# A change to a kernel

A Trainium2 kernel in Tile for eight cores. Each change is traced through the code before it is run; then its result is given, and at the end why.

## The inputs

From the reference program:

~~~python
D_MODEL = 1024
BATCH = 1
SEQ = 512
DEPTH = 1
CHUNK = 64
PLE_DIM = 256
D_FF = 2816
EPS = 1e-6
HG_HEADS = 8
HG_DK = 128
HG_DV = D_MODEL // HG_HEADS
HG_KDIM = HG_HEADS * HG_DK
HG_VDIM = HG_HEADS * HG_DV
HG_BLOCK = 16
M_DINNER = 2 * D_MODEL
M_HEADDIM = 64
M_HEADS = M_DINNER // M_HEADDIM
M_STATE = 128
M_GROUPS = 4
M_CONV = 4
M_CONV_DIM = M_DINNER + 2 * M_GROUPS * M_STATE
N_BRANCH = 2
kernel_name = 'hgrn2_mamba2_gated_macaron_block'
_first_inputs = setup_float32
_narrow_inputs = setup_float32
~~~

The reference program's inputs, by name, type and shape, before any split over the cores:

~~~text
x: bfloat16 [1, 512, 1024]
p: bfloat16 [1, 1, 512, 256]
ffn1_norm: bfloat16 [1, 1024]
ffn1_w13: bfloat16 [1, 1024, 5632]
ffn1_w2: bfloat16 [1, 2816, 1024]
mix_norm: bfloat16 [1, 1024]
w_in: bfloat16 [1, 1024, 11296]
conv_w: bfloat16 [1, 4, 3072]
conv_b: bfloat16 [1, 3072]
dt_bias: bfloat16 [1, 32]
a_log: bfloat16 [1, 32]
d_skip: bfloat16 [1, 32]
ssm_norm: bfloat16 [1, 2048]
hg_lb: bfloat16 [2, 1024]
hg_norm: bfloat16 [1, 1024]
w_hg_out: bfloat16 [1, 1024, 1024]
w_ssm_out: bfloat16 [1, 2048, 1024]
w_out: bfloat16 [1, 1024, 1024]
ffn2_norm: bfloat16 [1, 1024]
ffn2_w13: bfloat16 [1, 1024, 5632]
ffn2_w2: bfloat16 [1, 2816, 1024]
ple_norm: bfloat16 [1, 1024]
w_ple_gate: bfloat16 [1, 1024, 1024]
w_ple_proj: bfloat16 [1, 256, 1024]
final_norm: bfloat16 [1024]
~~~

## The kernel

This version passes the check below.

~~~python
import concourse.bass as bass
from concourse import mybir
A = mybir.ActivationFunctionType
O = mybir.AluOpType
BF = mybir.dt.bfloat16
F32 = mybir.dt.float32
F16 = mybir.dt.float16
AX = ("core_a", "core_b", "hbm")
P = 128
T = 512
NH = 2
TH = T // NH
OW = TH // 8
NC_H = TH // P
NB = TH // 32
EPS = 1e-6
FSZ = (128, 128, 96)
def input_shard_spec():
    return {
        "ffn1_w2": (None, AX, None),
        "ffn2_w2": (None, AX, None),
        "dt_bias": (None, AX),
        "a_log": (None, AX),
        "d_skip": (None, AX),
        "hg_lb": (None, AX),
        "hg_norm": (None, AX),
    }
CQ, CF, CG, CI, CDT, CX, CB, CC, CZ, CGA, CGB, CW = 0, 128, 256, 384, 512, 544, 800, 928, 1056, 1312, 1440, 1568
def kernel(tc, ins, outs):
    nc = tc.nc
    with (
        tc.sbuf_pool(name="w", bufs=1) as wp,
        tc.sbuf_pool(name="work", bufs=1) as wk,
        tc.psum_pool(name="ps", bufs=4) as pp,
    ):
        build(tc, nc, ins, outs, wp, wk, pp)
def build(tc, nc, ins, outs, wp, wk, pp):
    V, S, G, PE, SY = nc.vector, nc.scalar, nc.gpsimd, nc.tensor, nc.sync
    def psum(name, dt=F32, tag="p", bufs=4):
        return pp.tile([P, 512 if dt == F32 else 1024], dt, name=name, tag=tag, bufs=bufs)
    def psum_l(name):
        return psum(name, tag="l")
    def const(shape, dt, name, tag=None):
        return wp.tile(shape, dt, name=name, tag=tag or name)
    def work(shape, dt, name, tag=None, bufs=1):
        return wk.tile(shape, dt, name=name, tag=tag or name, bufs=bufs)
    def bc(ap, axis, shape):
        return ap.unsqueeze(axis).broadcast_to(shape)
    def after(inst, *deps, sync=False):
        for d in deps:
            tc.add_manual_dep(inst.ins, d.ins.name, mybir.DependencyInfo(
                mybir.DependencyClass.Sync if sync else mybir.DependencyClass.NoSync, mybir.DependencyReason.DATA), reason="order")
        return inst
    phases = {}
    marks = {}
    def phase(i, inst):
        prev = [k for k in phases if k < i]
        if prev:
            after(inst, *phases[max(prev)])
        phases.setdefault(i, []).append(inst)
        return inst
    paced = []
    hold = []
    def ld(out, in_):
        d = SY.dma_start(out=out, in_=in_)
        if len(paced) >= 3:
            after(d, paced[-3], sync=True)
        if hold and hold[-1][1]:
            after(d, hold[-1][0], sync=True)
            hold[-1][1] -= 1
        paced.append(d)
        return d
    ident = const([P, P], BF, "ident")
    ones = const([P, P], BF, "ones")
    V.memset(ones[:], 1.0)
    G.affine_select(out=ident[:], in_=ones[:], compare_op=O.is_equal, fill=0.0, base=0, pattern=[[-1, P]], channel_multiplier=1)
    warm = psum("warm")
    def keep_warm(n):
        for i in range(n):
            PE.matmul(warm[:, 0:P], ones[:], ones[:], start=True, stop=True)
    keep_warm(75)
    pid = SY.partition_id()
    gidx = pid // 2
    x, p = ins["x"], ins["p"]
    xt = const([P, 4, 1024], BF, "xt")
    pr1 = const([16, P], BF, "pr1")
    n1 = const([P, 8, T], BF, "n1")
    wf1 = const([P, 8, 704], BF, "wf1", "wslotA")
    wf1b = const([P, 3, 1024], BF, "wf1b")
    xs = x[0].rearrange("(i p) d -> p i d", p=P)
    def plain(out, in_):
        return SY.dma_start(out=out, in_=in_)
    def ld_w13(dst, src, k0, k1, f=plain):
        w = src[0].rearrange("(k p) n -> p k n", p=P)
        f(dst[:, k0:k1, 0:352], w[:, k0:k1, bass.ds(pid * 352, 352)])
        f(dst[:, k0:k1, 352:704], w[:, k0:k1, bass.ds(pid * 352 + 2816, 352)])
    def ld_w2(dst, src, f=plain):
        f(dst[:, 0:2, :], src[0, 0:256, :].rearrange("(m p) n -> p m n", p=P))
        f(dst[0:96, 2, :], src[0, 256:352, :])
    S.dma_start(out=xt[:, 0, :], in_=xs[:, 0, :])
    S.dma_start(out=xt[:, 1, :], in_=xs[:, 1, :])
    S.dma_start(out=pr1[0:8, :], in_=ins["ffn1_norm"][0].rearrange("(a b) -> a b", b=P))
    S.dma_start(out=pr1[8:16, :], in_=ins["mix_norm"][0].rearrange("(a b) -> a b", b=P))
    ld_w13(wf1, ins["ffn1_w13"], 0, 4)
    ld_w13(wf1, ins["ffn1_w13"], 4, 8)
    ld_w2(wf1b, ins["ffn1_w2"])
    SY.dma_start(out=xt[:, 2, :], in_=xs[:, 2, :])
    SY.dma_start(out=xt[:, 3, :], in_=xs[:, 3, :])
    xo = const([NH * OW, 1024], BF, "xo")
    po = const([NH * OW, 256], BF, "po")
    for h in range(NH):
        SY.dma_start(out=xo[h * OW:(h + 1) * OW, :], in_=x[0, bass.ds(pid * OW + h * TH, OW), :])
    win = const([P, 8, CW], BF, "win", "wslotB")
    wv = ins["w_in"][0].rearrange("(k p) n -> p k n", p=P)
    def ld_in(dst, width, off):
        return SY.dma_start(out=win[:, :, dst:dst + width], in_=wv[:, :, bass.ds(off, width)])
    ld_in(CI, 128, pid * 128 + 2048)
    ld_in(CDT, 4, pid * 4 + 9216)
    ld_in(CF, 128, pid * 128 + 1024)
    ld_in(CQ, 128, pid * 128)
    ld_in(CB, 128, gidx * 128 + 8192)
    ld_in(CC, 128, gidx * 128 + 8704)
    ld_in(CX, 256, pid * 256 + 6144)
    for h in range(NH):
        SY.dma_start(out=po[h * OW:(h + 1) * OW, :], in_=p[0, 0, bass.ds(pid * OW + h * TH, OW), :])
    NR = 79
    pr = const([NR, P], BF, "pr")
    def rows(r, n, src, eng=SY):
        eng.dma_start(out=pr[r:r + n, :], in_=src)
    for r, nm in ((0, "ffn1_norm"), (8, "mix_norm"), (16, "ffn2_norm"), (24, "ple_norm")):
        rows(r, 8, ins[nm][0].rearrange("(a b) -> a b", b=P), G)
    rows(32, 8, ins["final_norm"].rearrange("(a b) -> a b", b=P), G)
    rows(40, 16, ins["ssm_norm"][0].rearrange("(a b) -> a b", b=P), G)
    rows(56, 1, ins["hg_norm"][:, :], G)
    rows(57, 2, ins["hg_lb"][:, :], G)
    cw = ins["conv_w"][0]
    for j in range(4):
        rows(59 + 2 * j, 2, cw[j, bass.ds(pid * 256, 256)].rearrange("(a b) -> a b", b=P))
    rows(67, 4, cw[:, bass.ds(gidx * 128 + 2048, 128)])
    rows(71, 4, cw[:, bass.ds(gidx * 128 + 2560, 128)])
    rows(75, 2, ins["conv_b"][0, bass.ds(pid * 256, 256)].rearrange("(a b) -> a b", b=P))
    rows(77, 1, ins["conv_b"][:, bass.ds(gidx * 128 + 2048, 128)])
    rows(78, 1, ins["conv_b"][:, bass.ds(gidx * 128 + 2560, 128)])
    small = const([P, 3, 4], BF, "small")
    for i, nm in enumerate(("dt_bias", "a_log", "d_skip")):
        G.dma_start(out=small[:, i, :], in_=ins[nm][0].partition_broadcast(P))
    def ld_full(name, src, kt, tag=None):
        t = const([P, kt, 1024], BF, name, tag)
        for k in range(kt):
            ld(t[:, k, :], src[k * P:(k + 1) * P, :])
        return t
    tri = const([P, P], BF, "tri")
    tri16 = const([P, P], F16, "tri16")
    low16 = const([P, P], F16, "low16")
    one16 = const([P, P], F16, "one16")
    bmask = const([P, P], BF, "bmask")
    smask = const([P, NB, 32], F32, "smask")
    G.affine_select(out=tri[:], in_=ones[:], compare_op=O.is_ge, fill=0.0, base=0, pattern=[[1, P]], channel_multiplier=-1)
    V.tensor_copy(tri16[:], tri[:])
    V.memset(one16[:], 1.0)
    V.tensor_scalar(low16[:], tri[:], -1.0, 1.0, O.mult, O.add)
    G.affine_select(out=bmask[:].rearrange("p (b t) -> p b t", t=32), in_=tri[:].rearrange("p (b t) -> p b t", t=32),
                    compare_op=O.is_ge, fill=0.0, base=0, pattern=[[-32, 4], [0, 32]], channel_multiplier=1)
    V.memset(smask[:], 1.0)
    V.memset(smask[:, :, 0:1], 0.0)
    g1T = const([P, 16], F32, "g1T")
    t_ = psum("g1ps")
    PE.matmul(t_[:, 0:16], pr1[:], ident[0:16, 0:16], start=True, stop=True)
    V.tensor_copy(g1T[:, 0:8], t_[:, 0:8])
    V.tensor_scalar(g1T[:, 8:16], t_[:, 8:16], 0.375, None, O.mult)
    rc1 = [const([P, 8, 8, OW], BF, f"rc1_{h}") for h in range(NH)]
    na1 = [const([P, 8, 8, OW], BF, f"na1_{h}") for h in range(NH)]
    r3y = [const([P, 8, 2, OW], BF, f"r3y_{h}") for h in range(NH)]
    r3o = [const([P, 8, 3, OW], BF, f"r3o_{h}") for h in range(NH)]
    na2 = rc1
    rc2 = na1
    fin = [b[:].rearrange("p r j t -> p r (j t)").rearrange("p r (a d) -> p r a d", a=2) for b in rc1]
    bufs = rc1 + na1 + r3y + r3o
    with tc.collective(replica_groups=[list(range(8))], shared_outs=[b[:] for b in bufs], sems=7 * NH) as cc:
        sems = iter(cc.sems)
        def gather(dst, src, whole=None):
            s = next(sems)
            inc = cc.remote_dma_broadcast_einops(dst[:], src, remote_sem=s, repeat="R p a b -> S p R a b")
            cc.wait_inc(s, inc, acquire=[(dst if whole is None else whole)[:]])
        def alltoall(dst, src):
            s = next(sems)
            inc = cc.remote_dma_broadcast_einops(dst[:], src, remote_sem=s, rearrange="R p S a b -> S p R a b")
            cc.wait_inc(s, inc, acquire=[dst[:]])
        I32 = mybir.dt.int32
        RS = 0.375
        def rsqrt_from_sum(ss_ps, n, inv_d, name, tags=None):
            tags = tags or [name + t for t in ("_hx", "_y0", "_a", "_y1")]
            hx = work([P, n], F32, name + "_hx", tags[0])
            V.tensor_scalar(hx[:], ss_ps, inv_d, EPS, O.mult, O.add)
            y0 = work([P, n], F32, name + "_y0", tags[1])
            V.tensor_scalar(y0[:].bitcast(I32), hx[:].bitcast(I32), -0.5, float(0x5F3759DF), O.mult, O.add)
            a = work([P, n], F32, name + "_a", tags[2])
            V.tensor_tensor(a[:], y0[:], y0[:], O.mult)
            V.tensor_tensor(a[:], a[:], hx[:], O.mult)
            V.scalar_tensor_tensor(a[:], a[:], -10.0 / 3, a[:], O.add, O.mult)
            y = work([P, n], F32, name + "_y", tags[3])
            V.scalar_tensor_tensor(y[:], a[:], 5.0, y0[:], O.add, O.mult)
            return y
        def own_norm(h_t, gain, name, perm=False, tag="p"):
            sq = work([P, 8, OW], BF, "on_sq")
            V.tensor_tensor(sq[:], h_t[:], h_t[:], O.mult)
            yield
            ps = psum("on_ps", tag=tag)
            for k in range(8):
                PE.matmul(ps[:, 0:OW], ones[:], sq[:, k, :], start=(k == 0), stop=(k == 7))
            hg = work([P, 8, OW], F32, "on_hg")
            G.tensor_tensor(hg[:], h_t[:], bc(gain, 2, [P, 8, OW]), O.mult)
            r = rsqrt_from_sum(ps[:, 0:OW], OW, 1.0 / 1024, "on")
            out = work([P, 8, OW], BF, "on_out", bufs=2)
            if perm:
                V.tensor_tensor(out[:].rearrange("p (a c) t -> p c a t", a=2), hg[:].rearrange("p (c a) t -> p c a t", a=2),
                                r[:].unsqueeze(1).unsqueeze(1).broadcast_to([P, 4, 2, OW]), O.mult)
            else:
                marks["norm", name] = V.tensor_tensor(out[:], hg[:], bc(r[:], 1, [P, 8, OW]), O.mult)
            return out
        def ffn(h, mov, w13, w2, dst, ph):
            hid = work([P, 3, TH], BF, "hid", bufs=2)
            for m, sz in enumerate(FSZ):
                ps = psum_l("ffn_ps")
                for j in range(2):
                    for k in range(8):
                        c = j * 352 + m * P
                        PE.matmul(ps[0:sz, j * TH:(j + 1) * TH], w13[:, k, c:c + sz], mov(k), start=(k == 0), stop=(k == 7))
                    if j == 0:
                        yield
                sg = work([P, TH], BF, "ffn_sg", bufs=2)
                phase(ph, S.activation(sg[0:sz, :], ps[0:sz, 0:TH], A.Silu))
                marks["hid", ph, h, m] = V.tensor_tensor(hid[0:sz, m, :], ps[0:sz, TH:2 * TH], sg[0:sz, :], O.mult)
                yield
            pk = work([P, 8, 8, OW], BF, f"pk{h}")
            pss = {}
            def w2mm(j2, jj, ms):
                if j2 not in pss:
                    pss[j2] = psum("w2_ps")
                j = 2 * j2 + jj
                for m in ms:
                    sz = FSZ[m]
                    PE.matmul(pss[j2][:, jj * TH:(jj + 1) * TH], w2[0:sz, m, j * P:(j + 1) * P], hid[0:sz, m, :], start=(m == 0), stop=(m == 2))
            for j2 in range(3):
                w2mm(j2, 0, (0, 1))
            for j2 in range(4):
                w2mm(j2, 0, (2,) if j2 < 3 else (0, 1, 2))
                w2mm(j2, 1, (0, 1, 2))
                o_ = pk[:, :, 2 * j2:2 * j2 + 2, :].rearrange("p s j t -> p j s t")
                i_ = pss[j2][:].rearrange("p (j s t) -> p j s t", j=2, s=8)
                if j2 == 3:
                    V.tensor_copy(o_[:, 0], i_[:, 0])
                    marks["pk", ph, h] = S.copy(o_[:, 1], i_[:, 1])
                elif j2 % 2:
                    S.copy(o_, i_)
                else:
                    V.tensor_copy(o_, i_)
                if j2 < 3:
                    yield
            alltoall(dst, pk[:])
            yield
        def reduce8(src):
            ps = psum("red_ps")
            for r in range(8):
                PE.matmul(ps[:, 0:8 * OW], ident[:], src[:, r, :, :].rearrange("p j t -> p (j t)"), start=(r == 0), stop=(r == 7))
            return ps[:, 0:8 * OW].rearrange("p (j t) -> p j t", j=8)
        with tc.manual_schedule(engines={mybir.EngineType.PE, mybir.EngineType.Activation}):
            ss1 = const([P, 4], F32, "ss1")
            gmix = g1T[:, 8:16]
            def start_norm(i0):
                xns = [work([P, 1024], BF, "xn", "pk0" if i % 2 else "xn") for i in (i0, i0 + 1)]
                junk = work([P, 1024], BF, "junk", "pk1")
                S.activation(junk[:], xt[:, i0, :], A.Square, accum_out=ss1[:, i0:i0 + 1])
                V.tensor_tensor_reduce(xns[1][:], xt[:, i0 + 1, :], xt[:, i0 + 1, :], 1.0, 0.0, O.mult, O.add, ss1[:, i0 + 1:i0 + 2])
                r1 = rsqrt_from_sum(ss1[:, i0:i0 + 2], 2, 1.0 / 1024, "st")
                for i in (i0, i0 + 1):
                    V.tensor_scalar(xns[i - i0][:], xt[:, i, :], r1[:, i - i0:i - i0 + 1], RS, O.mult, O.mult)
                return xns
            def start_T(i, xn):
                tp = psum("xT_ps", BF)
                for k in range(8):
                    PE.transpose(tp[:, k * P:(k + 1) * P], xn[:, k * P:(k + 1) * P], ident[:])
                return tp
            def start_evac(i, tp, k0, k1):
                return V.tensor_tensor(n1[:, k0:k1, i * P:(i + 1) * P], tp[:, k0 * P:k1 * P].rearrange("p (k t) -> p k t", k=k1 - k0), bc(g1T[:, k0:k1], 2, [P, k1 - k0, P]), O.mult)
            def adv(g, n=1):
                for _ in range(n):
                    next(g, None)
            with tc.manual_schedule(engines={mybir.EngineType.DVE}):
                xa = start_norm(0)
                tps = []
                for i in range(2):
                    tps.append(start_T(i, xa[i]))
                    keep_warm(8 + 8 * i)
                for k in (0, 4):
                    for i in range(2):
                        start_evac(i, tps[i], k, k + 4)
                xb = start_norm(2)
            def ffn1(h):
                return ffn(h, lambda k: n1[:, k, h * TH:(h + 1) * TH], wf1, wf1b, rc1[h], 0)
            F10 = ffn1(0)
            adv(F10, 5)
            start_evac(2, start_T(2, xb[0]), 0, 8)
            adv(F10)
            start_evac(3, start_T(3, xb[1]), 0, 8)
            adv(F10, 9)
            xoT = const([P, 8, NH * OW], BF, "xoT")
            tp = psum("xo_ps", BF)
            for k in range(8):
                PE.transpose(tp[:, k * 64:(k + 1) * 64], xo[:, k * P:(k + 1) * P], ident[0:64, 0:64])
            V.tensor_copy(xoT[:], tp[:, 0:512].rearrange("p (k t) -> p k t", k=8))
            hgS = [None]
            ssS = [None]
            h1 = [const([P, 8, OW], F32, f"h1_{h}") for h in range(NH)]
            h2 = [const([P, 8, OW], F32, f"h2_{h}") for h in range(NH)]
            h3 = h1
            def norm1(h):
                ps = reduce8(rc1[h])
                V.scalar_tensor_tensor(h1[h][:], ps, 0.5, xoT[:, :, h * OW:(h + 1) * OW], O.mult, O.add)
                n = yield from own_norm(h1[h], gmix, "a")
                gather(na1[h], n[:])
                yield
            def mm8(ps, col, h):
                for k in range(8):
                    PE.matmul(ps, win[:, k, col:col + P], na1[h][:, :, k, :], start=(k == 0), stop=(k == 7))
            def mixer(h):
                sndy = work([P, 8, 2, OW], BF, "sndy")
                sndo = work([P, 8, 3, OW], BF, "sndo")
                ph = 4 * h
                def st(ap):
                    return ap.rearrange("p (s t) -> p s t", s=8)
                nt = work([P, 8, 8, OW], BF, "nt", tag="pk0")
                marks["nt", h] = V.tensor_copy(nt[:].rearrange("p k r t -> p r k t"), na1[h][:])
                yield
                fq_ps = psum("fq_ps")
                mm8(fq_ps[:, 0:TH], CF, h)
                mm8(fq_ps[:, TH:2 * TH], CQ, h)
                th = work([P, TH], F32, "th")
                phase(ph + 1, S.activation(th[:], fq_ps[:, 0:TH], A.Tanh, scale=0.5))
                f = work([P, TH], F32, "f")
                V.tensor_scalar(f[:], th[:], c1, c0, O.mult, O.add)
                kk = work([P, TH], BF, "kk")
                V.tensor_scalar(kk[:], th[:], nc1, c1, O.mult, O.add)
                q = work([P, TH], BF, "q")
                S.activation(q[:], fq_ps[:, TH:2 * TH], A.Copy, scale=float(P) ** -0.5)
                yield
                i_ps = psum("i_ps")
                W = CDT + 4 - CI
                for c in range(NC_H):
                    for k in range(8):
                        PE.matmul(i_ps[:, c * 256:c * 256 + W], nt[:, k, 4 * c:4 * c + 4, :].rearrange("p r t -> p (r t)"), win[:, k, CI:CI + W], start=(k == 0), stop=(k == 7))
                iv = i_ps[:].rearrange("p (c e) -> p c e", c=NC_H)
                vv = work([P, NC_H, P], BF, "vv")
                S.copy(vv[:], iv[:, :, 0:P])
                for j in range(4):
                    G.tensor_copy(vblk[h][32 * j:32 * j + 32, :, j, :], vv[32 * j:32 * j + 32, :, :])
                dtx = work([P, NC_H, 4], F32, "dtx")
                V.tensor_tensor(dtx[:], iv[:, :, P:P + 4], bc(small[:, 0, :], 1, [P, NC_H, 4]), O.add)
                na = work([P, NC_H, 4], F32, "na")
                V.tensor_scalar(na[:], dtx[:], -1.0, None, O.mult)
                V.tensor_tensor(na[:], na[:], dtx[:], O.min)
                phase(ph + 2, S.preload_act_table_set("natural_log_exp_and_others"))
                if h == 0:
                    phase(ph + 2, S.activation(aneg[:], small[:, 1, :], A.Exp))
                phase(ph + 2, S.activation(na[:], na[:], A.Exp))
                yield
                ps = psum("cx_ps")
                for m, col in enumerate((CB, CC)):
                    mm8(ps[:, m * TH:(m + 1) * TH], col, h)
                lf = work([P, TH], F32, "lf", tag="th")
                phase(ph + 2, S.activation(lf[:], f[:], A.Ln))
                phase(ph + 2, S.activation(na[:], na[:], A.Ln, bias=1.0))
                dt = work([P, NC_H, 4], F32, "dt")
                V.scalar_tensor_tensor(dt[:], dtx[:], 0.0, na[:], O.max, O.add)
                a16 = work([P, NC_H, 4], F16, "a16")
                at = work([P, NC_H, 4], F32, "at")
                V.tensor_tensor(at[:], dt[:], bc(aneg[:], 1, [P, NC_H, 4]), O.mult)
                V.tensor_scalar(a16[:], at[:], -1.0, -60000.0, O.mult, O.max)
                S.copy(xr[1][:, :, 3 + h * TH:3 + (h + 1) * TH], ps[:].rearrange("p (m t) -> p m t", m=2))
                yield
                ps = psum("cx_ps")
                for m, col in enumerate((CX, CX + P)):
                    mm8(ps[:, m * TH:(m + 1) * TH], col, h)
                g = work([P, NB, 32], F32, "g")
                gf = g[:].rearrange("p b t -> p (b t)")
                V.tensor_tensor_scan(gf, smask[:].rearrange("p b t -> p (b t)"), lf[:], 0.0, O.mult, O.add)
                d1 = work([P, NB, 32], F32, "d1")
                d2 = work([P, NB, 32], F32, "d2")
                V.tensor_tensor(d2[:], g[:, :, 31:32].broadcast_to([P, NB, 32]), g[:], O.subtract)
                G.tensor_tensor(d1[:], g[:], g[:, :, 15:16].broadcast_to([P, NB, 32]), O.subtract)
                e = [work([P, TH], BF, f"e{i}") for i in range(4)]
                d1f, d2f = d1[:].rearrange("p b t -> p (b t)"), d2[:].rearrange("p b t -> p (b t)")
                phase(ph + 3, S.activation(e[3][:], d2f, A.Exp))
                dec = work([P, NB], F32, "dec")
                phase(ph + 3, S.activation(dec[:], g[:, :, 31], A.Exp))
                phase(ph + 3, S.activation(e[0][:], d1f, A.Exp))
                phase(ph + 3, S.activation(e[1][:], d1f, A.Exp, scale=-1.0))
                phase(ph + 3, S.activation(e[2][:], gf, A.Exp))
                S.copy(xr[0][:, :, 3 + h * TH:3 + (h + 1) * TH], ps[:].rearrange("p (m t) -> p m t", m=2))
                yield
                gz_ps = psum_l("gz_ps")
                mm8(gz_ps[:, 0:TH], CG, h)
                mm8(gz_ps[:, TH:2 * TH], CZ, h)
                yield
                ke = work([P, TH], BF, "ke")
                V.tensor_tensor(ke[:], kk[:], e[3][:], O.mult)
                kt_ps = psum("kt_ps", BF)
                for c in range(NC_H):
                    PE.transpose(kt_ps[:, c * P:(c + 1) * P], ke[:, c * P:(c + 1) * P], ident[:])
                ket = work([P, NC_H, P], BF, "ket")
                S.copy(ket[:], kt_ps[:, 0:TH].rearrange("p (c d) -> p c d", c=NC_H))
                qm = work([P, TH], BF, "qm")
                G.tensor_tensor(qm[:], q[:], e[0][:], O.mult)
                km = work([P, TH], BF, "km")
                G.tensor_tensor(km[:], kk[:], e[1][:], O.mult)
                qs = work([P, TH], BF, "qs")
                G.tensor_tensor(qs[:], q[:], e[2][:], O.mult)
                yield
                w_ps = psum("w_ps")
                for c in range(NC_H):
                    PE.matmul(w_ps[:, 8 * c:8 * c + 4], low16[:], a16[:, c, :], start=True, stop=True)
                    PE.matmul(w_ps[:, 8 * c + 4:8 * c + 8], one16[:], a16[:, c, :], start=True, stop=True)
                wd = work([P, NC_H, 8], F32, "wd")
                phase(ph + 3, S.activation(wd[:], w_ps[:, 0:8 * NC_H].rearrange("p (c e) -> p c e", c=NC_H), A.Exp))
                Es, Ws = [], []
                for c in range(NC_H):
                    atri = work([P, 4, P], F16, "atri", bufs=2)
                    V.tensor_tensor(atri[:], bc(tri16[:], 1, [P, 4, P]), bc(a16[:, c, :], 2, [P, 4, P]), O.mult)
                    af = atri[:].rearrange("p h t -> p (h t)")
                    sg_ps = psum("sg_ps")
                    PE.matmul(sg_ps[:], low16[:], af, start=True, stop=True)
                    E = work([P, 4, P], BF, "E", bufs=2)
                    phase(ph + 3, S.activation(E[:].rearrange("p h t -> p (h t)"), sg_ps[:], A.Exp))
                    ac_ps = psum("ac_ps")
                    PE.matmul(ac_ps[:], one16[:], af, start=True, stop=True)
                    Wt = work([P, 4, P], BF, "Wt", bufs=2)
                    phase(ph + 3, S.activation(Wt[:].rearrange("p h t -> p (h t)"), ac_ps[:], A.Exp))
                    Es.append(E)
                    Ws.append(Wt)
                yield
                kv = []
                for c in range(NC_H):
                    ps = psum("kv_ps")
                    PE.matmul(ps[:], ket[:, c, :], vblk[h][:, c, :, :].rearrange("p j v -> p (j v)"), start=True, stop=True)
                    kv.append(ps)
                states = []
                prev = hgS[0]
                for b in range(NB):
                    states.append(prev)
                    if h == NH - 1 and b == NB - 1:
                        break
                    cur = wk.tile([P, P], BF, name=f"hS{b}", tag=f"hS{b}")
                    src = kv[b // 4][:, (b % 4) * P:(b % 4 + 1) * P]
                    if prev is None:
                        V.tensor_copy(cur[:], src)
                    else:
                        V.scalar_tensor_tensor(cur[:], prev[:], dec[:, b:b + 1], src, O.mult, O.add)
                    prev = cur
                hgS[0] = prev
                at_ps = psum("at_ps")
                for c in range(NC_H):
                    PE.matmul(at_ps[:, c * P:(c + 1) * P], km[:, c * P:(c + 1) * P], qm[:, c * P:(c + 1) * P], start=True, stop=True)
                atm = work([P, NC_H, P], BF, "atm")
                V.tensor_tensor(atm[:], at_ps[:, 0:TH].rearrange("p (c t) -> p c t", c=NC_H), bc(bmask[:], 1, [P, NC_H, P]), O.mult)
                yield
                zg_ps = psum_l("zg_ps")
                mm8(zg_ps[:, 0:TH], CZ + P, h)
                mm8(zg_ps[:, TH:2 * TH], CGA, h)
                yield
                xc = [None] * 4
                for m2 in (1, 0):
                    cps = psum_l("cv_ps")
                    for m in range(2):
                        for j in range(4):
                            PE.matmul(cps[:, m * TH:(m + 1) * TH], diag[:, 2 * m2 + m, j, :], xr[m2][:, m, h * TH + j:h * TH + j + TH], start=(j == 0), stop=(j == 3))
                    for m in range(2):
                        i = 2 * m2 + m
                        t = work([P, TH], BF, f"xc{i}")
                        phase(ph + 4, S.activation(t[:], cps[:, m * TH:(m + 1) * TH], A.Silu, bias=cbias[:, i:i + 1]))
                        xc[i] = t
                yield
                o_ps = psum("o_ps")
                for c in range(NC_H):
                    PE.matmul(o_ps[:, c * P:(c + 1) * P], vv[:, c, :], atm[:, c, :], start=True, stop=False, skip_group_check=True)
                    for j in range(4):
                        b = 4 * c + j
                        if states[b] is not None:
                            PE.matmul(o_ps[:, b * 32:b * 32 + 32], states[b][:], qs[:, b * 32:b * 32 + 32], start=False, stop=(j == 3), skip_group_check=True)
                osq = work([P, TH], BF, "osq")
                S.activation(osq[:], o_ps[:, 0:TH], A.Square)
                yield
                gb_ps = psum("gb_ps")
                mm8(gb_ps[:, 0:TH], CGB, h)
                yield
                os_ps = o_ps[:, TH:2 * TH]
                PE.matmul(os_ps, ones[:], osq[:], start=True, stop=True)
                sg = work([P, TH], BF, "sg")
                phase(ph + 4, S.activation(sg[:], gz_ps[:, 0:TH], A.Silu))
                sz = [work([P, TH], BF, f"sz{m}") for m in range(2)]
                phase(ph + 4, S.activation(sz[0][:], gz_ps[:, TH:2 * TH], A.Silu))
                phase(ph + 4, S.activation(sz[1][:], zg_ps[:, 0:TH], A.Silu))
                for m, src in enumerate((zg_ps[:, TH:2 * TH], gb_ps[:, 0:TH])):
                    t = work([P, TH], F32, "gt", "s1")
                    phase(ph + 4, S.activation(t[:], src, A.Tanh, scale=0.5))
                    G.tensor_scalar(sndo[:, :, 1 + m, :], st(t[:]), 0.5, 0.5, O.mult, O.add)
                yield
                parts = []
                for c in range(NC_H):
                    cs = slice(c * P, (c + 1) * P)
                    g_ps2 = psum("g_ps2", tag="l" if c else "p")
                    xt_ps = g_ps2[:, P:P + 192].bitcast(BF)
                    PE.transpose(xt_ps[:, 2 * P:3 * P], xc[2][:, cs], ident[:])
                    for m in range(2):
                        PE.transpose(xt_ps[:, m * P:(m + 1) * P], xc[m][:, cs], ident[:])
                    PE.matmul(g_ps2[:, 0:P], xc[2][:, cs], xc[3][:, cs], start=True, stop=True)
                    Gm = work([P, P], BF, "Gm", bufs=2)
                    gm = V.tensor_tensor(Gm[:], g_ps2[:, 0:P], tri[:], O.mult)
                    M = work([P, 4, P], BF, "M", bufs=2)
                    mi = V.tensor_tensor(M[:], Es[c][:], bc(Gm[:], 1, [P, 4, P]), O.mult)
                    Cw = work([P, 4, P], BF, "Cw", bufs=2)
                    G.tensor_tensor(Cw[:], Ws[c][:], bc(xc[3][:, cs], 1, [P, 4, P]), O.mult)
                    xd = work([P, 4, 64], BF, "xd", bufs=2)
                    V.tensor_tensor(xd[:], xt_ps[:, 0:256].rearrange("p (h e) -> p h e", h=4), bc(dt[:, c, :], 2, [P, 4, 64]), O.mult)
                    xw = work([P, 4, 64], BF, "xw", bufs=2)
                    G.tensor_tensor(xw[:], xd[:], bc(wd[:, c, 0:4], 2, [P, 4, 64]), O.mult)
                    bt = work([P, P], BF, "bt", bufs=2)
                    S.copy(bt[:], xt_ps[:, 256:384])
                    parts.append((M, Cw, xd, xw, bt))
                yield
                y_ps = psum_l("y_ps")
                for c, (M, Cw, xd, xw, bt) in enumerate(parts):
                    cs = slice(c * P, (c + 1) * P)
                    if c:
                        yield
                    prev = ssS[0]
                    for m in range(2):
                        reg = y_ps[:, m * TH + c * P:m * TH + (c + 1) * P]
                        PE.matmul(reg, diagd[:, m, :], xc[m][:, cs], start=True, stop=False, skip_group_check=True)
                        for hh in (2 * m, 2 * m + 1):
                            dst = reg[64 * (hh % 2):64 * (hh % 2) + 64, :]
                            last = hh % 2 == 1
                            PE.matmul(dst, xd[:, hh, :], M[:, hh, :], start=False, stop=last and prev is None, skip_group_check=True)
                            if prev is not None:
                                PE.matmul(dst, prev[:, hh, :], Cw[:, hh, :], start=False, stop=last, skip_group_check=True)
                    if not (h == NH - 1 and c == NC_H - 1):
                        k_ps = psum("k_ps")
                        PE.matmul(k_ps[:, 0:256], bt[:], xw[:].rearrange("p h e -> p (h e)"), start=True, stop=True)
                        kvv = k_ps[:, 0:256].rearrange("p (h e) -> p h e", h=4)
                        cur = wk.tile([P, 4, 64], BF, name=f"sS{c}", tag=f"sS{c}")
                        if prev is None:
                            V.tensor_copy(cur[:], kvv)
                        else:
                            s1 = work([P, 4, 64], F32, "s1")
                            V.tensor_tensor(s1[:], prev[:], bc(wd[:, c, 4:8], 2, [P, 4, 64]), O.mult)
                            V.tensor_tensor(cur[:], s1[:], kvv, O.add)
                        ssS[0] = cur
                for m in range(2):
                    sy = V.tensor_tensor(sndy[:, :, m, :], st(y_ps[:, m * TH:(m + 1) * TH]), st(sz[m][:]), O.mult)
                alltoall(r3y[h], sndy[:])
                yield
                og = work([P, TH], F32, "og", tag="on_hg")
                after(V.scalar_tensor_tensor(og[:], o_ps[:, 0:TH], ghg, sg[:], O.mult, O.mult), sy)
                orr = rsqrt_from_sum(os_ps, TH, 1.0 / P, "or", ["s1", "t1", "orr_a", "s1"])
                V.tensor_tensor(sndo[:, :, 0, :], st(og[:]), st(orr[:]), O.mult)
                alltoall(r3o[h], sndo[:])
                yield
            def mid(h, a_first):
                ysq = work([P, 8, 2, OW], BF, "ysq")
                yv = r3y[h][:]
                V.tensor_tensor(ysq[:], yv, yv, O.mult)
                ps = psum("ys_ps")
                n = 0
                for par in range(2):
                    for m in range(2):
                        PE.matmul(ps[:, 0:4 * OW], ones[:], ysq[:].rearrange("p (g e) m t -> p e g m t", e=2)[:, par, :, m, :], start=(n == 0), stop=(n == 3))
                        n += 1
                yg = work([P, 8, 2, OW], F32, "yg", tag="xn")
                G.tensor_tensor(yg[:], yv, bc(gssm.rearrange("p (r m) -> p r m", m=2), 3, [P, 8, 2, OW]), O.mult)
                r = rsqrt_from_sum(ps[:, 0:4 * OW], 4 * OW, 1.0 / 512, "yr")
                yn = work([P, 8, 2, OW], BF, "yn")
                V.tensor_tensor(yn[:].rearrange("p (g e) m t -> p g (e m) t", e=2), yg[:].rearrange("p (g e) m t -> p g (e m) t", e=2),
                                bc(r[:].rearrange("p (g t) -> p g t", g=4), 2, [P, 4, 4, OW]), O.mult)
                yield
                a_ps, b_ps = psum_l("a_ps"), psum_l("b_ps")
                def out_a():
                    for M in range(8):
                        for k in range(8):
                            PE.matmul(a_ps[:, M * OW:(M + 1) * OW], whg[k // 4][:, k % 4, M * P:(M + 1) * P], r3o[h][:, k, 0, :], start=(k == 0), stop=(k == 7))
                    t1 = work([P, 8, OW], F32, "t1")
                    V.tensor_tensor(t1[:], v8(a_ps), r3o[h][:, :, 1, :], O.mult)
                    return t1
                def out_b():
                    for M in range(8):
                        for k in range(16):
                            PE.matmul(b_ps[:, M * OW:(M + 1) * OW], wss[:, k, M * P:(M + 1) * P], yn[:, k // 2, k % 2, :], start=(k == 0), stop=(k == 15))
                    t2 = work([P, 8, OW], F32, "t2", "on_hg")
                    V.tensor_tensor(t2[:], v8(b_ps), r3o[h][:, :, 2, :], O.mult)
                    return t2
                def v8(t):
                    return t[:, 0:8 * OW].rearrange("p (j t) -> p j t", j=8)
                first, second = (out_a, out_b) if a_first else (out_b, out_a)
                ta = first()
                yield
                tb = second()
                mx = work([P, 8, OW], BF, "mx")
                V.tensor_tensor(mx[:], ta[:], tb[:], O.add)
                yield
                c_ps = psum_l("c_ps")
                for M in range(8):
                    for k in range(8):
                        PE.matmul(c_ps[:, M * OW:(M + 1) * OW], wou[:, k, M * P:(M + 1) * P], mx[:, k, :], start=(k == 0), stop=(k == 7))
                V.tensor_tensor(h2[h][:], v8(c_ps), h1[h][:], O.add)
                n2 = yield from own_norm(h2[h], gff2, "b", tag="l")
                gather(na2[h], n2[:])
                yield
            def tail(h):
                q_ps = psum("pp_ps")
                for M in range(8):
                    for k in range(2):
                        PE.matmul(q_ps[:, M * OW:(M + 1) * OW], wpp[:, k, M * P:(M + 1) * P], poT[:, k, h * OW:(h + 1) * OW], start=(k == 0), stop=(k == 1))
                ppv = work([P, 8, OW], F32, "ppv", "s1")
                V.tensor_copy(ppv[:], q_ps[:, 0:8 * OW].rearrange("p (j t) -> p j t", j=8))
                yield
                ps = reduce8(rc2[h])
                V.scalar_tensor_tensor(h3[h][:], ps, 0.5, h2[h][:], O.mult, O.add)
                n3 = yield from own_norm(h3[h], gple, "c", tag="l")
                yield
                g_ps = psum("pg_ps")
                for M in range(8):
                    for k in range(8):
                        PE.matmul(g_ps[:, M * OW:(M + 1) * OW], wpg[:, k, M * P:(M + 1) * P], n3[:, k, :], start=(k == 0), stop=(k == 7))
                tg = work([P, 8, OW], F32, "tg", tag="th")
                S.activation(tg[:].rearrange("p j t -> p (j t)"), g_ps[:, 0:8 * OW], A.Tanh, scale=0.5)
                u = work([P, 8, OW], F32, "u", tag="f")
                V.scalar_tensor_tensor(u[:], tg[:], 1.0, ppv[:], O.add, O.mult)
                h4 = work([P, 8, OW], F32, "h4", tag="d1")
                V.scalar_tensor_tensor(h4[:], u[:], 0.5, h3[h][:], O.mult, O.add)
                on = yield from own_norm(h4, gfin, "d", perm=True, tag="l")
                yield
                tp = psum("f_ps", BF)
                for a in range(2):
                    PE.transpose(tp[:, a * P:(a + 1) * P], on[:, a * 4:(a + 1) * 4, :].rearrange("p j t -> p (j t)"), ident[:])
                fs = work([P, 2, P], BF, "fs", tag="ke")
                V.tensor_copy(fs[:], tp[:, 0:256].rearrange("p (a d) -> p a d", a=2))
                gather(fin[h], fs[:], rc1[h])
                ov = outs[0][0, h * TH:(h + 1) * TH, :].rearrange("(r t) (c f) -> c t r f", t=OW, c=4)
                for c in range(4):
                    SY.dma_start(out=ov[c], in_=fin[h][c * 32:(c + 1) * 32, :, :, :].rearrange("p r a d -> p r (a d)"))
                yield
            for d in (ld_in(CG, 128, pid * 128 + 3072), ld_in(CZ, 256, pid * 256 + 4096),
                      ld_in(CGA, 128, pid * 128 + 9248), ld_in(CGB, 128, pid * 128 + 10272)):
                after(d, marks["pk", 0, 0], sync=True)
            N0, N1 = norm1(0), norm1(1)
            F11 = ffn1(1)
            adv(F11, 4)
            adv(N0)
            adv(F11)
            adv(N0)
            adv(F11)
            PT = const([P, NR], F32, "PT")
            t_ = psum("pt_ps")
            PE.matmul(t_[:, 0:NR], pr[:], ident[0:NR, 0:NR], start=True, stop=True)
            V.tensor_copy(PT[:, 57:NR], t_[:, 57:NR])
            V.tensor_scalar(PT[:, 16:57], t_[:, 16:57], RS, None, O.mult)
            gff2, gple, gfin, gssm, ghg = PT[:, 16:24], PT[:, 24:32], PT[:, 32:40], PT[:, 40:56], PT[:, 56:57]
            dsk = const([P, 2], F32, "dsk")
            V.tensor_copy(dsk[0:64, :], small[0:64, 2, :].rearrange("p (m e) -> p e m", e=2)[:, 0, :])
            V.tensor_copy(dsk[64:P, :], small[64:P, 2, :].rearrange("p (m e) -> p e m", e=2)[:, 1, :])
            diagd = const([P, 2, P], BF, "diagd")
            for m in range(2):
                V.tensor_scalar(diagd[:, m, :], ident[:], dsk[:, m:m + 1], None, O.mult)
            cbias = PT[:, 75:79]
            poT = const([P, 2, NH * OW], BF, "poT")
            tp = psum("po_ps", BF)
            for k in range(2):
                PE.transpose(tp[:, k * 64:(k + 1) * 64], po[:, k * P:(k + 1) * P], ident[0:64, 0:64])
            V.tensor_copy(poT[:], tp[:, 0:128].rearrange("p (k t) -> p k t", k=2))
            xr = [const([P, 2, 3 + T], BF, f"xr{m}") for m in range(2)]
            for m in range(2):
                V.memset(xr[m][:, :, 0:3], 0.0)
            vblk = [const([P, NC_H, 4, P], BF, "vblk")] * NH
            G.memset(vblk[0][:], 0.0)
            diag = const([P, 4, 4, P], BF, "diag", "wpp")
            for m in range(4):
                for j in range(4):
                    col = 59 + 2 * j + m if m < 2 else (67 + j if m == 2 else 71 + j)
                    G.tensor_scalar(diag[:, m, j, :], ident[:], PT[:, col:col + 1], None, O.mult)
            adv(F11, 9)
            lbt = const([P, 4], F32, "lbt")
            V.tensor_tensor(lbt[:, 0:1], PT[:, 57:58], PT[:, 58:59], O.subtract)
            phase(0, S.activation(lbt[:, 0:1], lbt[:, 0:1], A.Tanh, scale=0.5))
            V.tensor_scalar(lbt[:, 1:2], lbt[:, 0:1], -0.25, 0.25, O.mult, O.add)
            V.tensor_scalar(lbt[:, 2:3], lbt[:, 0:1], 0.25, 0.75, O.mult, O.add)
            V.tensor_scalar(lbt[:, 3:4], lbt[:, 0:1], 0.25, -0.25, O.mult, O.add)
            c1, c0, nc1 = lbt[:, 1:2], lbt[:, 2:3], lbt[:, 3:4]
            aneg = const([P, 4], F32, "aneg")
            hold.append([marks["norm", "a"], 3])
            wss = ld_full("wss", ins["w_ssm_out"][0], 16)
            wou = ld_full("wou", ins["w_out"][0], 8)
            whg = [ld_full("whg0", ins["w_hg_out"][0, 0:512, :], 4, "xt"), ld_full("whg1", ins["w_hg_out"][0, 512:1024, :], 4, "n1")]
            wf2 = const([P, 8, 704], BF, "wf2", "wslotA")
            wf2b = const([P, 3, 1024], BF, "wf2b", "wf1b")
            ld_w13(wf2, ins["ffn2_w13"], 0, 4, ld)
            ld_w13(wf2, ins["ffn2_w13"], 4, 8, ld)
            ld_w2(wf2b, ins["ffn2_w2"], ld)
            def ffn2(h):
                return ffn(h, lambda k: na2[h][:, :, k, :], wf2, wf2b, rc2[h], 8)
            M0, M1 = mixer(0), mixer(1)
            adv(M0, 5)
            adv(N1)
            adv(M0, 3)
            adv(N1)
            adv(M0, 6)
            adv(M1)
            adv(M0)
            adv(M1)
            adv(M0)
            adv(M1)
            adv(M0)
            adv(M1, 2)
            adv(M0)
            adv(M1, 3)
            D0, D1 = mid(0, False), mid(1, True)
            F20, F21 = ffn2(0), ffn2(1)
            adv(D0)
            adv(M1, 2)
            adv(D0)
            adv(D0)
            adv(M1)
            adv(D0)
            adv(M1)
            adv(D0)
            hold.append([marks["norm", "b"], 3])
            wpp = ld_full("wpp", ins["w_ple_proj"][0], 2)
            wpg = ld_full("wpg", ins["w_ple_gate"][0], 8, "wslotB")
            adv(M1, 3)
            adv(F20)
            adv(M1)
            adv(F20)
            adv(M1, 9)
            adv(F20, 2)
            adv(D1)
            adv(F20, 1)
            adv(D1)
            adv(D1)
            adv(F20, 1)
            adv(D1)
            adv(F20, 1)
            adv(D1)
            adv(F20, 9)
            T0, T1 = tail(0), tail(1)
            adv(T0)
            adv(F21, 4)
            adv(T0)
            adv(F21)
            adv(T0)
            adv(F21, 9)
            adv(T0)
            keep_warm(8)
            adv(T0)
            adv(T1)
            keep_warm(4)
            adv(T1)
            adv(T0)
            keep_warm(6)
            adv(T1)
            keep_warm(16)
            adv(T1)
            keep_warm(20)
            adv(T1)
            adv(T1, 9)
~~~

## The check

Each version is built for the chip and then run in the instruction-level simulator with its race detector on. The run must end, and the outputs must be finite and agree with the reference within bounds. A version can fail by a data race, a semaphore race, a deadlock, NaN or inf, wrong values, a read of memory that it has not written, or a refusal by the build. The simulator fills memory that was never written with NaN and refuses most reads of bytes that still belong to an earlier tile. Tile gives a tile its slot at its first write; tiles of one tag take their slots in the order in which the code first writes them, while other ready work may be reordered; a deadlock over slots is found when the kernel is built. The race detector takes semaphore waits and drains, with what follows from them, as order. Queue order serves between TensorE's matmuls and transposes, except in the row-tile case below; on another engine it does not order a compute instruction's write after an earlier compute instruction's read, whatever the distance. It also counts as data races, when nothing orders them, two engines on one PSUM bank and 32-partition quadrant, reads included; two matmuls from different row tiles of one tiling mode into one bank and quadrant; and two Pool instructions in which different Q7 cores both read or both write the same 16 partitions, the cores being counted from each operand's start partition. A wait on an engine's compute instruction covers its earlier compute instructions. Most reads of SBUF or PSUM bytes last written under another tensor's name are refused, padding included.

## Change 1, to the kernel above

~~~diff
--- before.py
+++ after.py
@@ -559,7 +559,7 @@
                 alltoall(r3y[h], sndy[:])
                 yield
                 og = work([P, TH], F32, "og", tag="on_hg")
-                after(V.scalar_tensor_tensor(og[:], o_ps[:, 0:TH], ghg, sg[:], O.mult, O.mult), sy)
+                after(V.scalar_tensor_tensor(og[:], o_ps[:, 0:TH], ghg, sg[:], O.mult, O.mult), marks["nt", 1] if h == 0 else mi)
                 orr = rsqrt_from_sum(os_ps, TH, 1.0 / P, "or", ["s1", "t1", "orr_a", "s1"])
                 V.tensor_tensor(sndo[:, :, 0, :], st(og[:]), st(orr[:]), O.mult)
                 alltoall(r3o[h], sndo[:])
@@ -583,6 +583,7 @@
                 yield
                 a_ps, b_ps = psum_l("a_ps"), psum_l("b_ps")
                 def out_a():
+                    yield from ()
                     for M in range(8):
                         for k in range(8):
                             PE.matmul(a_ps[:, M * OW:(M + 1) * OW], whg[k // 4][:, k % 4, M * P:(M + 1) * P], r3o[h][:, k, 0, :], start=(k == 0), stop=(k == 7))
@@ -591,6 +592,8 @@
                     return t1
                 def out_b():
                     for M in range(8):
+                        if M == 4:
+                            yield
                         for k in range(16):
                             PE.matmul(b_ps[:, M * OW:(M + 1) * OW], wss[:, k, M * P:(M + 1) * P], yn[:, k // 2, k % 2, :], start=(k == 0), stop=(k == 15))
                     t2 = work([P, 8, OW], F32, "t2", "on_hg")
@@ -599,9 +602,9 @@
                 def v8(t):
                     return t[:, 0:8 * OW].rearrange("p (j t) -> p j t", j=8)
                 first, second = (out_a, out_b) if a_first else (out_b, out_a)
-                ta = first()
-                yield
-                tb = second()
+                ta = yield from first()
+                yield
+                tb = yield from second()
                 mx = work([P, 8, OW], BF, "mx")
                 V.tensor_tensor(mx[:], ta[:], tb[:], O.add)
                 yield
@@ -723,29 +726,19 @@
             D0, D1 = mid(0, False), mid(1, True)
             F20, F21 = ffn2(0), ffn2(1)
             adv(D0)
-            adv(M1, 2)
-            adv(D0)
+            adv(M1, 7)
             adv(D0)
             adv(M1)
             adv(D0)
-            adv(M1)
-            adv(D0)
+            adv(M1, 9)
+            adv(D0, 3)
             hold.append([marks["norm", "b"], 3])
             wpp = ld_full("wpp", ins["w_ple_proj"][0], 2)
             wpg = ld_full("wpg", ins["w_ple_gate"][0], 8, "wslotB")
-            adv(M1, 3)
+            adv(D1, 4)
             adv(F20)
-            adv(M1)
+            adv(D1)
             adv(F20)
-            adv(M1, 9)
-            adv(F20, 2)
-            adv(D1)
-            adv(F20, 1)
-            adv(D1)
-            adv(D1)
-            adv(F20, 1)
-            adv(D1)
-            adv(F20, 1)
             adv(D1)
             adv(F20, 9)
             T0, T1 = tail(0), tail(1)
~~~

### Trace

**1. The hunks.**
- Hunk 1: in `mixer`, the NoSync edge into the `og` instruction now comes from `marks["nt", 1]` (h=0) or `mi` (h=1), no longer from `sy`. It touches `og` (tag `on_hg`), the `o_ps` bank and the VectorE order.
- Hunk 2: `out_a` gets `yield from ()`.
- Hunk 3: `out_b` yields at `M == 4`. It touches the `b_ps` bank (tag `l`).
- Hunk 4: both are called through `yield from`. `ta`, `tb` and `mx` are touched.
- Hunk 5: the order of M1, D0, D1 and F20 changes. Tags `on_hg`, `t1`, `s1`, `l`, `p`, `wpp`, `wslotB` and the semaphore iterator are in reach.

**2. Does each mark exist at its read?** The `mixer` yields, numbered: 1 nt, 2 q, 3 na, 4 xr[1], 5 xr[0], 6 gz, 7 qs, 8 E/W, 9 atm, 10 zg, 11 conv, 12 osq, 13 gb, 14 gates, 15 parts, 16 y for c=0, 17 r3y, 18 r3o.
M0 reaches 5, 8, then 14. `adv(M1)` then runs M1's step 1 and sets `marks["nt", 1]`. M0 runs step 18 later, after 15, 16 and 17, so the key is there. For h=1, `mi` is bound in step 15, before step 18. Both producers are VectorE instructions traced earlier, and neither depends on an `og`: `nt` needs `na1[1]` and slot `pk0`, and `mi` needs `Es` and `Gm`. No cycle comes from the edges.

**3. Did the lost `sy` edge carry an order that `og` needs?** `og` reads `o_ps[:, 0:TH]`, `ghg` and `sg`. The hazard is PE writing `os_ps = o_ps[:, TH:2 * TH]` in the same bank. That is one tile, and Tile serializes same-bank pairs of two engines within a tensor, so `og` waits for that matmul. `osq` feeds the matmul, so the ScalarE read is finished by then too. `y_ps` is another bank and another tile. The edge was NoSync in any case, so no semaphore went with it.

**4. The generators.** `out_b` holds a `yield`, so it is a generator and `return t2` becomes the value of `yield from`. `out_a` has `yield from ()`, so it too is a generator, with no stop. `ta` and `tb` are tiles, not generator objects.
D0 (`a_first` False) now stops at: 1 yn, 2 half of b, 3 t2, 4 mx, 5 sq in `own_norm`, 6 gather. D1 stops at: 1 yn, 2 t1, 3 half of b, 4 mx, 5 sq, 6 gather.

**5. The new schedule by hand.** M1 stands at 8.
- `adv(D0)`: D0=1.
- `adv(M1, 7)`: M1=15.
- `adv(D0)`: D0=2.
- `adv(M1)`: M1=16.
- `adv(D0)`: D0=3.
- `adv(M1, 9)`: M1 runs 17 and 18 and ends.
- `adv(D0, 3)`: D0=6, which sets `marks["norm", "b"]` inside `own_norm`. The next line, `hold.append([marks["norm", "b"], 3])`, finds it.
- D1=4, F20=1, D1=5, F20=2, D1=6, `adv(F20, 9)`.

F20 has 6 + 3 + 1 = 10 stops, so 2 + 9 exhausts it. D1 ends at 6, past its gather. Nothing is left unissued.

**6. Split accumulation in `b_ps`.** The break falls between M=3 and M=4. Group M=3 has its `stop` at k=15, and M=4 begins with `start`. The Trainium skill's PSUM page says a starting matmul clears the bank's written bits, not its data, so columns 0 to 127 stay. The PE work in between, M1 step 16, goes to `y_ps` and `k_ps`, other live tiles and so other banks. `y_ps` groups also run whole per (c, m): the break at step 16 is between c=0 and c=1.

**7. Slot crossing on `on_hg` and `t1`.** Both tags have one slot. In code order `on_hg` now goes `t2` (D0=3), `og` (M1=18), D0's `hg`. `t1` goes M1's `orr_y0` (18), then D0's `t1` (step 4).
Can this close a ring? `og` waits for the release of `t2`, whose last reader is `mx`. `mx` needs D0's `t1`, which needs `orr_y0` released. `orr_y0` comes after `og` in the code, so an in-order VectorE would stick here.
VectorE's manual schedule covers only `start_norm(0)` to `start_norm(2)`; the outer one names PE and Activation. So ready VectorE work may pass `og`. Does the chain need `og`? `hx` reads `os_ps` and takes `s1`, whose earlier holder, M1's `s1` of c=0, is read by `cur` and freed. `orr_y0` reads `hx`; `orr_a` has its own tag; `y` reuses `s1` once `hx` is read. None reads `og`. After `y`, `orr_y0` is free, D0's `t1` is written, `mx` runs, `t2` is freed, and `og` and the `sndo` multiply follow.
On PE, `out_a` needs only `whg` and `r3o[0]`, and no M1 matmul before it waits for `og`. The chain is long but acyclic.

**8. PSUM slots.** `warm` lives to the end, leaving three `p` slots. M1 9: `kv` twice and `at_ps`, three. M1 12 to 13: `o_ps` and `gb_ps`. M1 15: `o_ps` and the first `g_ps2`, after ScalarE's step 14 frees `gb_ps`. M1 16: `k_ps` joins. At most three.
Tag `l`: M1 11 has `gz`, `zg` and two `cv`, four. Step 14 frees `gz` and `zg`; then come the second `g_ps2`, `b_ps`, `y_ps`, and `a_ps` when `g_ps2` may still be held, four. `c_ps` waits for frees by `t2`, `t1` and `sy`, none of which waits for it. F20's first `ffn_ps` stays open across D1's `c_ps`, at most two or three live.

**9. Collectives.** `next(sems)` is taken in code order: r3y[1], r3o[1], na2[0], na2[1], rc2[0]. The total stays 14, the same on every core. r3o[1]'s send rests on `mx` of D0, which rests on r3o[0] only, and D1's PE work comes behind both. For reuse, na2[0] overwrites `rc1[0]`, reduced long before. rc2[0] overwrites `na1[0]`, whose last matmul on each peer is M0 step 13, ahead of that peer's r3o[0]. rc2[1] overwrites `na1[1]`, read by M1 ahead of r3o[1], which D1 takes in before F21. Fin over na2[0] still follows rc2[0] from all peers.

**10. Weight slots and phases.** `wpp` reuses `diag` and `wpg` reuses `win`; M1's last reads of both now precede the loads in the code. Phase 8 of M1 and of F20 fall in code order on ScalarE. `yn` of D0 is read through step 3, before D1 writes the next.

**11. Weighing.** No race, stale read or value change was found. The riskiest place is `og` behind `t2` on the single `on_hg` slot. It is closed by `rsqrt_from_sum(os_ps, TH, 1.0 / P, "or", ...)`, which does not read `og` and so frees `t1` first on an unpinned VectorE. The leftover risk is a slot deadlock if the scheduler handled that chain differently. The forecast is a pass.

Verdict before the run: it passes the check (chance of passing: 86 in 100).

### Result

The version deadlocked.

~~~text
concourse.bass_interp.DeadlockException: Deadlock detected!
Tile og_1606 (needed by I-1607, InstTensorScalarPtr from kernel.py::562) is waiting for a slot of tag 'on_hg' of pool 'work' (bufs=1); all of that tag's slots are held by t2_1590.
If the tiles on a line above must be live at the same time, raise bufs= for their tag or give some of them another tag.
Core 0, ins I-1609, InstTensorScalarPtr from kernel.py::194 deadlocked waiting for instruction I-1607, InstTensorScalarPtr from kernel.py::562 to start in instruction I-1609
Core 0, ins I-1611, InstTensorScalarPtr from kernel.py::196 deadlocked waiting for instruction I-1609, InstTensorScalarPtr from kernel.py::194 to complete in instruction I-1611
Core 0, ins I-1613, InstTensorTensor from kernel.py::198 deadlocked waiting for instruction I-1611, InstTensorScalarPtr from kernel.py::196 to complete in instruction I-1613
Core 0, ins I-1614, InstTensorTensor from kernel.py::199 deadlocked waiting for instruction I-1613, InstTensorTensor from kernel.py::198 to complete in instruction I-1614
Core 0, ins I-1614, InstTensorTensor from kernel.py::199 deadlocked waiting for instruction I-1609, InstTensorScalarPtr from kernel.py::194 to complete in instruction I-1614
Core 0, ins I-1615, InstTensorScalarPtr from kernel.py::200 deadlocked waiting for instruction I-1614, InstTensorTensor from kernel.py::199 to complete in instruction I-1615
Core 0, ins I-1617, InstTensorScalarPtr from kernel.py::202 deadlocked waiting for instruction I-1611, InstTensorScalarPtr from kernel.py::196 to complete in instruction I-1617
Core 0, ins I-1617, InstTensorScalarPtr from kernel.py::202 deadlocked waiting for instruction I-1615, InstTensorScalarPtr from kernel.py::200 to complete in instruction I-1617
Core 0, ins I-1617, InstTensorScalarPtr from kernel.py::202 deadlocked waiting for instruction I-1609, InstTensorScalarPtr from kernel.py::194 to start in instruction I-1617
Core 0, ins I-1618, InstTens
~~~

## Trying a fix

The message says og_1606 (I-1607, line 562) waits for `on_hg`, held by t2_1590, and that I-1609 (line 194, `hx`) waits for I-1607 to start. Trace step 7 denied that link; it likely comes from the order kept between two accesses to the `o_ps` bank. I-1611 (line 196) is `orr_y0` on tag `t1` and waits for I-1609. The message is cut at I-1618. New line `adv(M1, 9)` traces `og` and `orr_y0` after D0's `t2` but before D0's `t1`. So `t1` waits for `orr_y0`, that for `hx`, that for `og`, that for `t2`, and `t2` is freed only by `mx`, which needs `t1`. The repair must trace `mx` before M1's last step. Placing one D0 step there leaves TensorE's order unchanged, as that M1 step has no matmul.

~~~diff
--- before.py
+++ after.py
@@ -731,6 +731,8 @@
             adv(M1)
             adv(D0)
+            adv(M1)
+            adv(D0)
             adv(M1, 9)
-            adv(D0, 3)
+            adv(D0, 2)
             hold.append([marks["norm", "b"], 3])
             wpp = ld_full("wpp", ins["w_ple_proj"][0], 2)
~~~

D0's `t1` and `mx` now come before `og` and `orr_y0`, so both slot waits point at work traced earlier and the ring is gone. D0 still ends at stop 6 with `marks["norm", "b"]` set, M1 still ends, and semaphores, TensorE and ScalarE keep their order. PSUM counts stay as traced. The remaining risk is a second fault that this one hid, in the D1 and F20 order; it looks small. Chance of passing: 85 in 100.

The patched version passed the check.

The run confirms that tracing `mx` before M1's last step lets the build and the simulated run finish, though the patched version was not run on a chip. It does not prove why I-1609 waits for I-1607. The half of the ring through D0's `t1` and `mx` is read from the code, since the message is cut before it. "The repair must trace `mx` before M1's last step" is too strong: by the same reading another tag for `og`, if it fits in SBUF, would also break the ring; that was not run. The patch cures the fault and keeps the change's other lines, but `og` still waits for `mx` on the single `on_hg` slot, where a separate tag could free it.

## Why change 1 failed

Two things decide the case: the check's own rule that tiles of one tag are first written in code order and a new one waits until the last use of the tile whose slot it takes, and the wait of `hx` for `og` to start, which the message shows. On one-slot tags a ring therefore closes when one chain's tile waits for the slot of an operand that an instruction of another chain still has to read, the instruction's other operand waits for the slot of a second tile of the first chain, and that second tile cannot be freed until the first is written.

In the passing kernel D0's third advance issued `mx` before M1 reached `og`, so the slot waits on `on_hg` and `t1` pointed at work traced earlier.

On a chip. The build stops while the instructions are being ordered, so no program exists and nothing reaches a chip.

The trace in hindsight. Step 7 drew the ring and then judged it wrongly: "The chain is long but acyclic". That none of the instructions reads `og` is true, but `hx` waited for `og` to start all the same. Step 11 repeats the error where it says that `rsqrt_from_sum` "frees `t1` first on an unpinned VectorE". The trace took data dependence and tags as the only edges, and inferred from an unpinned VectorE that `hx` may pass `og`.

Step 3 had the clue. It named `o_ps[:, 0:TH]` and `os_ps = o_ps[:, TH:2 * TH]` as one bank, yet weighed TensorE's write to it and ScalarE's read, not the second VectorE read. The code issues `hx` right after `og` on that tile, and interleaves `t2`, `og` and `orr_y0`, `t1` over two one-slot tags. That was reason enough to rate the ring a likely deadlock, though the exact edge is seen only in the message.

The advance counts of steps 4 and 5 hold on a recount. Step 9's claim that D0's `mx` "rests on r3o[0] only" leaves out `r3y[0]`, which reaches `mx` through `yn` and `t2`; this has no part in the ring.

To carry over. When a reordering of generators puts another chain's tiles between two operands of one instruction on one-slot tags, do not count on later same-engine work passing the blocked writer where both read one PSUM tile.
